# A change to a kernel

A Trainium2 kernel in raw Bass. Each change is traced through the code before it is run; then its result is given, and at the end why.

## The inputs

From the reference program:

~~~python
D_MODEL = 1024
BATCH = 1
SEQ = 256
DEPTH = 1
N_HEADS = 8
QK_NOPE_DIM = 64
QK_ROPE_DIM = 32
V_HEAD_DIM = 64
Q_LORA_RANK = 256
KV_LORA_RANK = 256
ROPE_THETA = 10000.0
ATTN_WIDTH = N_HEADS * V_HEAD_DIM
Q_BLOCK = 128
FOURIER_GROUPS = 8
FOURIER_GROUP_DIM = 64
FOURIER_WIDTH = FOURIER_GROUPS * FOURIER_GROUP_DIM
N_BRANCHES = 2
N_EXPERT_GROUPS = 4
EXPERTS_PER_GROUP = 8
N_EXPERTS = N_EXPERT_GROUPS * EXPERTS_PER_GROUP
TOP_K_INNER = 2
D_EXPERT = 256
N_ADA = 6
EPS = 1e-6
IN_SIZES = (Q_LORA_RANK, KV_LORA_RANK, QK_ROPE_DIM, FOURIER_WIDTH, N_BRANCHES * D_MODEL)
IN_SPLITS = tuple(int(v) for v in np.cumsum(IN_SIZES)[:-1])
IN_COLS = int(sum(IN_SIZES))
DEPTH_2 = 2
GRID_W = 64
CTX_LEN = 256
HEAD_DIM = 64
NA_HEADS = D_MODEL // 2 // HEAD_DIM
NA_WIN_ROWS = 8
NA_WIN_COLS = 16
DIFF_HEAD_DIM = 64
DIFF_V_DIM = 2 * DIFF_HEAD_DIM
DIFF_HEADS = D_MODEL // 2 // DIFF_V_DIM
NA_WIDTH = NA_HEADS * HEAD_DIM
DIFF_QK_WIDTH = DIFF_HEADS * 2 * DIFF_HEAD_DIM
N_MOD = 9
def setup_inputs(seed=0):
    out = dict(first_inputs(seed))
    for name, value in second_inputs(seed + 1).items():
        if name != "x":
            out[name + "_2"] = value
    return out
def setup_inputs(seed=0):
    import zlib
    import numpy as np
    out = dict(_drawn_inputs(seed))
    spreads = {}
    factors = {'g_norm_mix': 8.0,
     'g_q_lat': 8.0,
     'g_kv_lat': 8.0,
     'b_gates': 8.0,
     'g_norm_ffn': 2.821,
     'b_router_group': 6.133,
     'b_router_expert': 8.0,
     'na_rpb_2': 6.134}
    for name, (base, spread) in spreads.items():
        noise = np.random.default_rng([zlib.crc32(name.encode()), seed]).standard_normal(out[name].shape)
        drawn = base * np.exp(spread * noise) if base else spread * noise
        out[name] = __import__('jax').numpy.asarray(drawn.astype(out[name].dtype))
    for name, factor in factors.items():
        out[name] = (out[name] * factor).astype(out[name].dtype)
    return out
~~~

## The kernel

This version passes the check below. Parts that the changes do not touch are left out, as marked.

~~~python
import concourse.bass as bass
from concourse import mybir
from contextlib import ExitStack
import numpy as np
P = 128
D = 1024
KD = D // P
S = 256
TB = S // P
EPS = 1e-6
H1, NOPE, ROPE, VD = 8, 64, 32, 64
QKD = NOPE + ROPE
# ... lines 13 to 16 left out
FU = 256
D_FF = 2816
FF_UNITS = D_FF // FU
# ... lines 20 to 24 left out
PAGE = 2048
SLOTS = 3
# ... lines 27 to 66 left out
GSLOTS = S // P + NG - 1
NUNIT = GSLOTS * NE8
# ... lines 69 to 71 left out
def build(nc, pages, mpages, acts, vecs, mbias, small):
# ... lines 73 to 75 left out
    with ctx:
# ... lines 77 to 83 left out
        raw = sb("raw", [P, SLOTS, PAGE])
        W6 = sb("W6", [P, 2 * SLOTS, PAGE], f32r)
        WH, WL = W6[:, 0:SLOTS, :], W6[:, SLOTS:2 * SLOTS, :]
        mraw = sb("mraw", [P, MSLOTS, PAGE])
        MACC = sb("MACC", [P, 2, 2, FU])
        HT = sb("HT", [P, KD, S])
        CT = sb("CT", [P, KD, S])
        YH = sb("YH", [P, KD, S], f32r)
        YL = sb("YL", [P, KD, S], f32r)
        YC2 = sb("YC2", [P, 2, KD, S], f32r)
        YCH, YCL = YC2[:, 0], YC2[:, 1]
# ... lines 95 to 132 left out
            if len(dims) == 1:
                return v
            return v.rearrange(f"p ({' '.join(names)}) -> p {' '.join(names)}",
                               **{names[i]: dims[i] for i in range(1, len(dims))})
        G = reg(0, 16, S)
        XS = reg(0, KD, S)
        QK = reg(4096, 9, S, parts=QKD)
        POSI = reg(4096, S, parts=QKD).bitcast(i32)
        ANG = reg(4352, 2, S, parts=QKD)
        AK = reg(4864, 2, S, parts=QKD)
        U2 = reg(2048, TB, 2, 512)
        KH = reg(6400, H1, S, parts=QKD)
        KS = reg(8448, S, parts=QKD)
        QS = XR[0:QKD, 0:H1, :]
        BS = reg(5120, 4, 2, S)
        V1 = reg(8448, TB, H1 * VD)
        FT = reg(9472, 4, S)
        CSA = reg(10496, 2, S, parts=QKD)
        P1 = XR[:, 0:4, :].rearrange("p (a b) t -> p a b t", a=2)
        PT1 = XR[:, 4:8, :].rearrange("p (a b) t -> p a b t", a=2)
        PROB1 = [P1[:, 0], P1[:, 1], RT[:].rearrange("p (b t) -> p b t", b=TB)]
        YT = reg(4096, TB, D)
        RW = reg(8192, 8, 80)
        LGT = reg(2048, S, parts=NG + NEXP)
        EM = reg(8832, TB, P)
        ET = RR[:, 9088:9600].rearrange("p (a t) -> p a t", a=2)
        OSH, OSL = RR[:, 9600:9600 + D], RR[:, 2048:2048 + D]
        CWS = reg(10624, GSLOTS, NE8)
        IOTA, TRI, PIDX = CTf[:, 0:P], CTf[:, P:2 * P], CTf[:, 2 * P:2 * P + 1]
        GI = RW[:, 7, 64:64 + GSLOTS].bitcast(i32)
        OH, CW8 = RW[:, 3, 0:TB * NG].rearrange("p (t g) -> p t g", t=TB), RW[:, 3, 16:32].rearrange("p (t e) -> p t e", t=TB)
# ... lines 164 to 171 stand in the diff
        LANDED = {up: n for n, up in enumerate(LAND)}
        def expert_raw(u, part):
            return XRf if (u, part) == (1, 1) else raw[:, LANDED[u, part] % SLOTS, :]
        def expert_in(u, part):
            if (u, part) == (1, 1):
                return sem("expert_page_in_own"), 16
            n = LANDED[u, part]
            return sem(f"expert_page_in_{n % SLOTS}"), 16 * (n // SLOTS + 1)
        BY_VECTOR = [(2, 1)] + [(u, 1) for u in range(3, 36) if u not in MOD_UNITS]
        BY_POOL = [(u, part) for u in range(2, NUNIT) for part in range(2) if (u, part) not in BY_VECTOR]
        def low_done(u, part):
            if (u, part) in EARLY:
                return sem("expert_early_low"), EARLY.index((u, part)) + 1
# ... lines 185 to 194 stand in the diff
            return reg(6144, PAGE) if u % 2 == 0 else XRf if u < 4 * NE8 else reg(4096, PAGE)
        QA = reg(0, 4, S)
        KA = reg(1024, 4, 2 * S)
        VA = reg(3072, NKT, 512)
        P2 = reg(5120, 2, 2, 512)
        PROBA = reg(5120, 4, 512)
        PROBD = [P2[:, 0], P2[:, 1], CTf[:, 0:1024].rearrange("p (m t) -> p m t", m=2)]
        PT2 = reg(7168, 2, NKT, S)
        BT1 = reg(9216, NA_H - BTN, 6, GRID)
        CSB = reg(10368, 2, S)
        MG = XR[:, 4:8, :]
        CG = reg(0, KD, S)
        UU = reg(2048, KD, S + 2)
        VV = reg(4112, KD, S)
        def first_view(buf):
            return buf.rearrange("p (k n) -> p k n", k=KD)
        BY_DVE, BY_PE = (0, 2, 4, 6), (1, 3, 5, 7)
        FIRST = {0: first_view(mraw[:, 0, :]), 2: first_view(mraw[:, 1, :]), 4: reg(6400, KD, FU), 6: reg(8448, KD, FU),
                 1: reg(0, KD, FU), 3: reg(2048, KD, FU), 5: CT[:], 7: first_view(raw[:, SLOTS - 1, :])}
        ROWS = [reg(5376 + FU * j, FU, parts=1) for j in range(4)]
        def bias_of(h):
            return BT0[:, h, :, :] if h < BTN else BT1[:, h - BTN, :, :]
        PS = [ctx.enter_context(nc.psum_tensor(f"bank{b}", [P, 512], f32)) for b in range(8)]
        ACC, GU, MODB, MISC = (0, 1, 2, 3), (4, 5), 6, 7
        slot = [sem(f"page_in_{i}") for i in range(SLOTS)]
        mslot = [sem(f"mod_page_in_{i}") for i in range(MSLOTS)]
        s_hi = sem("page_hi")
        s_lo = sem("page_lo")
        s_page = sem("page_used")
        s_macc = sem("mod_summed")
        s_modp = sem("mod_product")
# ... lines 226 to 232 left out
        s_mhi, s_mlo = sem("expert_page_hi"), sem("expert_page_lo")
# ... lines 234 to 306 left out
        for half in range(2):
            for kind in range(2):
                for q in (2 * half, 2 * half + 1):
                    tile(f"br{'af'[kind]}{q}", 1, ((2, 3), (4, 5))[kind][q % 2:q % 2 + 1], "dve",
                         page=BR_AT + 2 * half + kind if q % 2 else None)
# ... lines 312 to 376 left out
        prev_free, last = {}, {}
# ... lines 378 to 390 left out
        OPERANDS = {"y": (YH, YL), "yc": (YCH, YCL)}
# ... lines 392 to 441 left out
        def _(sp):
# ... lines 443 to 487 left out
            for u in range(NUNIT + 1):
                if u < NUNIT:
                    for part in range(2):
                        if (u, part) != (1, 1) and LANDED[u, part] >= SLOTS:
                            sp.wait_ge(*low_done(*LAND[LANDED[u, part] - SLOTS]))
                        sp.dma_start(expert_raw(u, part), expert_page(u, part)).then_inc(expert_in(u, part)[0], 16)
                if u == 1:
                    first += [group_page(j) for j in range(1, GSLOTS)]
                if u:
                    if u == 2:
                        sp.wait_ge(*low_done(1, 1))
# ... lines 499 to 503 left out
            sp.wait_ge(*low_done(NUNIT - 1, 1))
# ... lines 505 to 525 left out
        def _(pool):
            def rest(p, i=0):
                pool.wait_ge(s_hi, i * SLOTS + (p + 1))
                nc.gpsimd.tensor_tensor(WL[:, p % SLOTS, :], raw[:, p % SLOTS, :], WH[:, p % SLOTS, :].bitcast(f32),
                                        ALU.subtract).then_inc(s_lo, 1)
# ... lines 531 to 535 left out
            p_ = nc.gpsimd
            pool.wait_ge(sem("in_pos"), 32)
            link(p_.tensor_copy(AK[:, 0, :], POSI))
            link(p_.tensor_scalar(ANG[:, 0, :], AK[:, 0, :], INVF[:, 0:1], None, ALU.mult))
            link(p_.tensor_copy(ANG[:, 1, :], ANG[:, 0, :]))
            MAGIC = 1.5 * 2.0 ** 23
            link(p_.tensor_scalar(AK[:, 0, :], ANG[:, 0, :], 1.0 / (2.0 * np.pi), 0.25, ALU.mult, ALU.add))
            link(p_.tensor_scalar(AK[:, 1, :], ANG[:, 1, :], 1.0 / (2.0 * np.pi), None, ALU.mult))
            link(p_.tensor_scalar(AK, AK, MAGIC, None, ALU.add))
            link(p_.tensor_scalar(AK, AK, MAGIC, None, ALU.subtract))
            two_pi = 2.0 * np.pi
            parts = []
            left = two_pi
            for scale in (2.0 ** 5, 2.0 ** 13, 2.0 ** 21):
                part = np.round(left * scale) / scale
                parts.append(float(part))
                left -= part
            parts.append(float(np.float32(left)))
            for part in parts:
                link(p_.tensor_scalar(CSA, AK, -part, None, ALU.mult))
                link(p_.tensor_tensor(ANG, ANG, CSA, ALU.add))
            link(p_.tensor_scalar(ANG[:, 0, :], ANG[:, 0, :], float(np.pi / 2), None, ALU.add))
            PI = float(np.nextafter(np.float32(np.pi), np.float32(0)))
            p_.tensor_scalar(ANG, ANG, PI, -PI, ALU.min, ALU.max).then_inc(sem("ang"), 1)
            def ring(p0, n):
                with pool.Fori(0, n // SLOTS) as i:
                    for q in range(SLOTS):
                        rest(p0 + q, i)
                for p in range(p0 + n // SLOTS * SLOTS, p0 + n):
                    rest(p)
            ring(0, PA["ctx_ff"])
            p_.iota(IOTA, [[1, P]], base=0, channel_multiplier=0, allow_small_or_imprecise_dtypes=True)
            p_.iota(PIDX, [[0, 1]], base=0, channel_multiplier=1, allow_small_or_imprecise_dtypes=True)\
                .then_inc(sem("iota"), 1)
            for u in range(2, NUNIT):
                for part in range(2):
                    if (u, part) not in BY_POOL:
# ... lines 573 to 585 stand in the diff
        @block.tensor
        def _(pe):
            mm = nc.tensor.matmul
            def mm3(out, w, x, start, stop):
                mm(out, w[0], x[0], start=start, stop=False, skip_group_check=True)
                mm(out, w[0], x[1], start=False, stop=False, skip_group_check=True)
                return mm(out, w[1], x[0], start=False, stop=stop, skip_group_check=True)
            def mm3x(out, x, w, start, stop):
                mm(out, x[0], w[0], start=start, stop=False, skip_group_check=True)
                mm(out, x[1], w[0], start=False, stop=False, skip_group_check=True)
                return mm(out, x[0], w[1], start=False, stop=stop, skip_group_check=True)
            def arrived(p, i=0):
                pe.wait_ge(s_lo, i * 2 * UNIT_PAGES + (p + 1))
                return WH[:, p % SLOTS, :], WL[:, p % SLOTS, :]
            def shaped(pair, pattern, **sizes):
                return [x.rearrange(pattern, **sizes) for x in pair]
            def mod_product(m, i=0, nv=1):
                pe.wait_ge(s_macc, i * 2 + (m + 1))
                if m:
                    pe.wait_ge(s_modev, i * 2 + m)
                for b in range(2):
                    for vi in range(nv):
                        last = mm(PS[MODB][:, S + 2 * b + vi:S + 2 * b + vi + 1], MACC[:, m % 2, vi, b * P:(b + 1) * P],
                                  ONES[:, 0:1], start=True, stop=True, skip_group_check=True)
                last.then_inc(s_modp, 1)
            def norm_chunk(n, c):
                ps = opened(pe, f"ss{n}") if c == 0 else bank(f"ss{n}")
                pe.wait_ge(s_sq, NCH * n + c + 1)
                for k in (2 * c, 2 * c + 1):
                    last = mm(ps[:, 0:S], ONES[:], XR[:, k, :], start=(k == 0), stop=(k == KD - 1), skip_group_check=True)
                if c == NCH - 1:
                    last.then_inc(s_tile, 1)
# ... lines 618 to 624 left out
            def tile_page(ps, x, w, high, low):
                for k in range(KD):
                    high(k)
                    for h in range(2):
                        o = ps[:, h * S:(h + 1) * S]
                        mm(o, w(0, k, h), x[0][:, k, :], start=(k == 0 and h == 0), stop=False, skip_group_check=True)
                        mm(o, w(1, k, h), x[0][:, k, :], start=False, stop=False, skip_group_check=True)
                    low(k)
                    for h in range(2):
                        last = mm(ps[:, h * S:(h + 1) * S], w(0, k, h), x[1][:, k, :], start=False, stop=(k == KD - 1),
                                  skip_group_check=True)
                return last
            def linear(p, ps, x, ready=None, k_tiles=KD, wcol=FU, off=0, inc=True):
# ... lines 638 to 648 left out
            Y, YC = (YH, YL), (YCH, YCL)
# ... lines 650 to 705 left out
            def row_sum(j):
                pe.wait_ge(sem(f"first_in_{BY_PE[j]}"), 16)
                for k in range(KD):
                    last = mm(PS[1 + j][0:1, 0:FU], CA[:, k, 0:1], FIRST[BY_PE[j]][:, k, :], start=(k == 0), stop=(k == KD - 1))
                last.then_inc(sem("row_summed"), 1)
            def row_turn(j):
                pe.wait_ge(sem("row_copied") if j < 3 else sem("last_row_copied"), j + 1 if j < 3 else 1)
                for b in range(2):
                    c = S + 2 * BY_PE[j] + b
                    last = mm(PS[MODB][:, c:c + 1], ROWS[j][:, b * P:(b + 1) * P], ONES[0:1, 0:1], start=True, stop=True,
                              skip_group_check=True)
                return last
            def column_sum(j):
                pe.wait_ge(sem("first_summed"), j + 1)
                for b in range(2):
                    c = S + 2 * BY_DVE[j] + b
                    mm(PS[MODB][:, c:c + 1], MACC[:, j // 2, j % 2, b * P:(b + 1) * P], ONES[:, 0:1], start=True, stop=True,
                       skip_group_check=True)
# ... lines 724 to 794 left out
            for t in range(TB):
                ps = opened(pe, f"v{t}")
                for k in range(KL):
                    last = mm3x(ps[:, :], [a[:, KL + k, t * P:(t + 1) * P] for a in YC], [a[:, k, :] for a in w],
# ... lines 799 to 821 left out
            def pv1(h):
# ... lines 823 to 827 left out
                for kb in range(TB):
                    last = mm(ps[o:o + VD, 0:S], V1[:, kb, h * VD:(h + 1) * VD], PT1[:, h % 2, kb, :],
                              start=(kb == 0), stop=(kb == TB - 1), skip_group_check=True)
# ... lines 831 to 863 left out
            for half in range(2):
                for kind, x in ((0, [a[:, 0:4, :] for a in YC]), (1, [a[:, 4:8, :] for a in YC])):
                    if half == 0:
                        pe.wait_ge(*((sem("at_done"), 4), (sem("fo_done"), 2))[kind])
                    for q in (2 * half, 2 * half + 1):
                        ps = opened(pe, f"br{'af'[kind]}{q}")
                        last = linear(BR_AT + 2 * half + kind, ps, x, k_tiles=4, wcol=512, off=(q % 2) * S, inc=(q % 2 == 1))
                        if q % 2 == 0:
                            last.then_inc(s_tile, 1)
                if half == 0:
# ... lines 874 to 888 left out
            def logits():
                ps = opened(pe, "rt")
                for k in range(KD):
                    pe.wait_ge(s_yf, KD + k + 1)
                    last = mm(ps[0:NG + NEXP, 0:S], WRT[:, k, :], XS[:, k, :], start=(k == 0), stop=(k == KD - 1),
                              skip_group_check=True)
# ... lines 895 to 906 left out
            def ranks():
# ... lines 908 to 910 left out
                mm(ps[:, 0:2 * NG], TRI, OH.rearrange("p t g -> p (t g)"), start=True, stop=False, skip_group_check=True)
                mm(ps[:, NG:2 * NG], ONES[:], OH[:, 0, :], start=False, stop=True, skip_group_check=True)
                mm(ps[:, 2 * NG:3 * NG], ONES[:], OH[:, 0, :], start=True, stop=False, skip_group_check=True)
                mm(ps[:, 2 * NG:3 * NG], ONES[:], OH[:, 1, :], start=False, stop=True, skip_group_check=True)\
                    .then_inc(sem("ranked"), 1)
            def gather(j, r):
# ... lines 917 to 923 left out
                for k in range(4):
                    for t in range(TB):
                        last = mm(ps[:, k * P:(k + 1) * P], YT[:, t, (4 * r + k) * P:(4 * r + k + 1) * P], EM[:, t, :],
                                  start=(t == 0), stop=(t == TB - 1), skip_group_check=True)
                last.then_inc(s_gat, 1)
            def aux(j):
                ps = PS[TURN if j == 0 else SPARE]
                if j:
                    pe.wait_ge(s_xl, 2 * j + 2)
                else:
                    pe.wait_ge(sem("comb"), 1)
                for t in range(TB):
                    nc.tensor.transpose(ps[:, t * P:(t + 1) * P], EM[:, t, :], IDENT[:])
                for t in range(TB):
                    last = mm(ps[:, S:S + NE8], EM[:, t, :], CW8[:, t, :], start=(t == 0), stop=(t == TB - 1),
                              skip_group_check=True)
                last.then_inc(s_aux, 1)
            def to_tokens(ps, j, r):
                for b in range(2):
                    k = 2 * r + b
                    mm(ps[:, b * S:(b + 1) * S], OSH[:, k * P:(k + 1) * P], ET[:, j % 2, :], start=True, stop=False,
                       skip_group_check=True)
                    last = mm(ps[:, b * S:(b + 1) * S], OSL[:, k * P:(k + 1) * P], ET[:, j % 2, :], start=False, stop=True,
                              skip_group_check=True)
                return last
            def scatter(j, r):
                if r == 0:
                    pe.wait_ge(s_osl, 2 * (j + 1))
                    pe.wait_ge(s_auxd, 2 * (j + 2))
                else:
                    pe.wait_ge(s_scd, 4 * j + r)
                to_tokens(PS[SPARE], j, r).then_inc(s_sct, 1)
            def last_scatter():
                for r in range(4):
                    if r % 2 == 0:
                        pe.wait_ge(s_osl, 2 * (GSLOTS - 1) + r // 2 + 1)
                    to_tokens(opened(pe, "acc_moe", r), GSLOTS - 1, r).then_inc(s_tile, 1)
# ... lines 961 to 968 stand in the diff
                    if u > 1:
                        pe.wait_ge(s_ghid, u - 1)
                    if u % NE8 == 0:
                        pe.wait_ge(s_xl, 2 * (u // NE8 + 1))
# ... lines 973 to 982 stand in the diff
                if KD - 1 in ks:
                    last.then_inc(s_gu, 1)
            def early_gate_up(u, part):
                ps, x = PS[GATE_UP[u % 2]], (XGH[0], XGL[0])
                if (u, part) == (0, 0):
                    pe.wait_ge(s_xl, 1)
                if u == 0:
# ... lines 990 to 997 stand in the diff
                            pe.wait_ge(s_xl, 2)
                        pe.wait_ge(*low_done(u, part))
                    last = mm3x(ps[:, part * S:(part + 1) * S], [a[:, k, :] for a in x], [w[:, k, :] for w in (hi, lo)],
                                k == 0, k == KD - 1)
                if part:
                    last.then_inc(s_gu, 1)
            def turn_hid(u):
                pe.wait_ge(s_ghid, u + 1)
                pe.wait_ge(s_ght, u)
                if u == 0:
                    pe.wait_ge(s_auxd, 2)
                for j in range(2):
                    last = nc.tensor.transpose(PS[TURN][:, j * P:(j + 1) * P], HID[:, j, :], IDENT[:])
                last.then_inc(s_gturn, 1)
            def down(u):
                pe.wait_ge(s_ght, u + 1)
                pe.wait_ge(sem(f"expert_down_in_{u % 2}"), 16 * (u // 2 + 1))
                if u % NE8 == 0 and u:
                    pe.wait_ge(s_osl, 2 * (u // NE8))
                w = down_page(u)
                for j in range(2):
                    for n in range(2):
                        last = mm(PS[OUT[n]][:, :], HTT[:, j, :], w[:, j * D + n * 512:j * D + n * 512 + 512],
                                  start=(u % NE8 == 0 and j == 0), stop=(u % NE8 == NE8 - 1 and j == 1), skip_group_check=True)
                last.then_inc(s_gdown, 1)
            logits()
            turn_tokens(0)
            turn_logits()
            turn_tokens(1)
            ranks()
            turn_tokens(2)
# ... lines 1029 to 1033 left out
            for u in range(NUNIT):
# ... lines 1035 to 1057 left out
                if u == NUNIT - 3:
                    pe.wait_ge(s_scd, 4 * (GSLOTS - 1))
                    norm(2)
            turn_hid(NUNIT - 1)
            down(NUNIT - 1)
# ... lines 1063 to 1073 left out
            def value(p, ps, x, inc):
                w = shaped(arrived(p), "p (k n) -> p k n", k=KD)
                for t in range(TB):
                    for k in range(KD):
                        last = mm3x(ps[:, t * S:(t + 1) * S], [a[:, k, t * P:(t + 1) * P] for a in x],
# ... lines 1079 to 1094 left out
            for a in range(NA_N + 3):
# ... lines 1096 to 1107 left out
                if a >= 3:
                    b = a - 3
                    h, qb = b // TB, b % TB
                    if qb == 1:
# ... lines 1112 to 1118 left out
                        for kt in range(NKT):
                            last = mm(ps[o:o + HD, 0:S], VA[:, kt, h * HD:(h + 1) * HD], PT2[:, h % 2, kt, :],
                                      start=(kt == 0), stop=(kt == NKT - 1), skip_group_check=True)
# ... lines 1122 to 1149 left out
            def subnorm_sum(t):
                ps = opened(pe, "sssub", t)
                pe.wait_ge(sem("sub_sq"), t + 1)
                for c in range(4):
                    last = mm(ps[:, c:c + 1], XR[:, 2 * t + c // TB, c % TB * P:(c % TB + 1) * P], ONES[:, 0:1],
                              start=True, stop=True, skip_group_check=True)
# ... lines 1156 to 1185 left out
            def subnorm_spread(t):
                pe.wait_ge(sem("sub_diagonal"), t + 1)
                mm(bank("sssub", t)[:, :], ONES[:], RT[:], start=True, stop=True, skip_group_check=True)\
                    .then_inc(sem("sub_spread"), 1)
            def out_half(q, half):
                w = shaped(arrived(PA["aout"] + q), "p (k n) -> p k n", k=KD)
                ps = opened(pe, "aout", q) if half == 0 else bank("aout", q)
                for b in range(2):
                    for k in range(4 * half, 4 * half + 4):
                        if half and q == 0 and b == 0:
# ... lines 1196 to 1198 left out
                if half:
# ... lines 1200 to 1242 left out
        def _(act):
# ... lines 1244 to 1272 left out
            def norm_scaled(n, ks=range(KD)):
# ... lines 1274 to 1277 left out
                for k in ks:
# ... lines 1279 to 1282 left out
            def split(p, i=0):
# ... lines 1284 to 1286 left out
                f(WH[:, p % SLOTS, :], raw[:, p % SLOTS, :], ACT.Copy).then_inc(s_hi, 1)
# ... lines 1288 to 1322 left out
            def row_copy(j):
                act.wait_ge(sem("row_summed"), j + 1)
                f(ROWS[j], PS[1 + j][0:1, 0:FU], ACT.Copy).then_inc(sem("row_copied"), 1)
# ... lines 1326 to 1353 left out
                        last = f(G[:, j, :], ps[:, b * S:(b + 1) * S], ACT.Sigmoid,
                                 bias=V[:, VCOL["b_gates"] + j:VCOL["b_gates"] + j + 1])
                    free(last, f"g{q}")
                    after(G_AT[q])
            gates((0, 1))
            def exp1(h):
                act.wait_ge(sem("mx1"), h + 1)
                ps = bank(f"s{h}")
                for qb in range(TB):
                    c = 4 * (h % 2) + qb
                    last = soft_exp(PROB1[h % 3][:, qb, :], ps[:, qb * S:(qb + 1) * S], ST[:, c:c + 1], ST[:, c + 2:c + 3])
                last.then_inc(sem("exp1"), 1)
            def copy1(h):
                ps = filled(act, f"pt{h}")
                f(PT1[:, h % 2, :, :], ps[:, :].rearrange("p (a t) -> p a t", a=2), ACT.Copy).then_inc(sem("pt1"), 1)
            for h in range(H1 + 2):
                if h < H1:
                    exp1(h)
                if h >= 2:
                    copy1(h - 2)
            act.wait_ge(sem("lam_dot"), 1)
            f(LAMT[:, 2:4], LAMT[:, 0:2], ACT.Exp).then_inc(sem("lam_exp"), 1)
            gates(range(2, 8))
            for q in range(4):
                after(BR_AT + q)
            norm(1, "wout", PA["wout"])
            after(PA["wout"] + 3)
            def state_norm():
                norm_result(3)
                norm_squares(4)
            def expert_split(u, part):
# ... lines 1385 to 1391 stand in the diff
                f(XGH[j % 2][:, 4 * r:4 * r + 4, :], ps[:, :].rearrange("p (k n) -> p k n", k=4), ACT.Copy).then_inc(s_xh, 1)
            def hid_copy(u):
                act.wait_ge(s_gturn, u + 1)
                if u:
                    act.wait_ge(s_gdown, u)
                f(HTT, PS[4][:, 0:2 * P].rearrange("p (j n) -> p j n", j=2), ACT.Copy).then_inc(s_ght, 1)
            def out_copy(j):
                act.wait_ge(s_gdown, NE8 * (j + 1))
                if j:
                    act.wait_ge(s_sct, 4 * j)
                for n in range(2):
                    f(OSH[:, n * 512:(n + 1) * 512], PS[n][:, :], ACT.Copy).then_inc(s_os, 1)
            for a in range(4):
                act.wait_ge(sem("tokens_turned"), a + 1)
                f(YT[:, a // 2, (a % 2) * 512:(a % 2) * 512 + 512], PS[1 + a][:, :], ACT.Copy).then_inc(sem("tokens_copied"), 1)
            routing_exp()
            act.wait_ge(s_page, PA["ctx_ff"])
            gathered_hi(0, 0)
# ... lines 1410 to 1417 stand in the diff
            split_halves(1)
            expert_split(1, 0)
            expert_split(1, 1)
            for u in range(NUNIT):
                if u:
                    hid_copy(u - 1)
                act.wait_ge(s_gu, u + 1)
                if u > 1:
                    act.wait_ge(s_ghid, u - 1)
                f(SIL[:, u % 2, :].rearrange("p (j n) -> p j n", j=2),
                  PS[2 + u % 2][:, :].rearrange("p (j g n) -> p j g n", j=2, g=2)[:, :, 0, :], ACT.Silu).then_inc(s_gsil, 1)
                if u + 2 < NUNIT:
                    expert_split(u + 2, 0)
                    expert_split(u + 2, 1)
                j, e = u // NE8, u % NE8
                if j and e == 0:
                    out_copy(j - 1)
                if j + 1 < GSLOTS and e in (5, 6):
                    gathered_hi(j + 1, e - 5)
                if u == 30:
                    act.wait_ge(s_em, GSLOTS)
                    act.dma_start(CT[:], acts[1]).then_inc(sem("in_ctx"), 16)
                if u == NUNIT - 5:
                    act.wait_ge(sem("in_ctx"), 16)
                    act.wait_ge(s_gdown, 32)
                    norm_squares(2)
                if u == NUNIT - 3:
                    norm_root(2)
                if u == NUNIT - 2:
                    norm_scaled(2, range(0, 3))
                if u == NUNIT - 1:
# ... lines 1449 to 1451 left out
            hid_copy(NUNIT - 1)
# ... lines 1453 to 1464 left out
            def queries(base):
                for q in range(2):
                    free(f(QA[:, 2 * q:2 * q + 2, :], two(filled(act, "qa", q)), ACT.Copy, scale=HD ** -0.5), "qa", q)
                    after(base + q)
            def key_half(nm, i, q, c):
                free(f(KA[:, 2 * q:2 * q + 2, c * S:(c + 1) * S], two(filled(act, nm, i)), ACT.Copy), nm, i)
# ... lines 1471 to 1479 left out
            for a in range(NA_N + 2):
# ... lines 1481 to 1485 left out
                if a >= 2:
# ... lines 1487 to 1489 left out
                    f(PT2[:, h % 2, :, qb * P:(qb + 1) * P], ps[:, :].rearrange("p (a t) -> p a t", a=NKT), ACT.Copy)\
# ... lines 1491 to 1507 left out
            for a in range(DF_N + 2):
# ... lines 1509 to 1514 left out
                if a >= 2:
# ... lines 1516 to 1518 left out
                    f(PT2[:, h % 2, :, qb * P:(qb + 1) * P], ps[:, :].rearrange("p (a t) -> p a t", a=NKT), ACT.Copy)\
# ... lines 1520 to 1534 left out
            for q in range(4):
                free(f(CG[:, 2 * q:2 * q + 2, :], two(filled(act, f"cg{q}")), ACT.Copy), f"cg{q}")
# ... lines 1537 to 1549 left out
        def _(dve):
# ... lines 1551 to 1563 left out
            def mod_sum(m, vectors, i=0):
# ... lines 1565 to 1568 left out
                for k in range(KD):
                    if k:
                        dve.wait_ge(s_mx, i * 2 * (KD - 1) + ((KD - 1) * m + k))
                    for slot_v, vi in enumerate(vectors):
                        part, c = PS[MISC][:, slot_v * FU:(slot_v + 1) * FU], CA[:, k, vi:vi + 1]
# ... lines 1574 to 1580 left out
            def mod_take(m, i=0, nv=1):
                dve.wait_ge(s_modp, i * 2 + (m + 1))
                cols = (lambda x: x[:, bass.ds(i * 4 + 2 * m, 2), 0:nv]) if not isinstance(i, int) else \
                    (lambda x: x[:, 2 * mod_at(m):2 * mod_at(m) + 2, 0:nv])
                v.tensor_tensor(cols(MODT), PS[MODB][:, S:S + 4].rearrange("p (b v) -> p b v", v=2)[:, :, 0:nv], cols(MB),
# ... lines 1586 to 1596 left out
            def norm_low(n, q):
                src, dst, gname, goff, sc, sh, vi = NORMS[n]
                hi, lo = OPERANDS[dst]
                dve.wait_ge(s_yf, KD * n + q + 1)
                v.scalar_tensor_tensor(out=lo[:, q, :], in0=XR[:, q, :], scalar=MODT[:, sh + q, vi:vi + 1],
                                       in1=hi[:, q, :].bitcast(f32), op0=ALU.add, op1=ALU.subtract).then_inc(s_y, 1)
# ... lines 1603 to 1615 left out
            def norm_tiles(n, ks, low=True):
                src, dst, gname, goff, sc, sh, vi = NORMS[n]
                for k in ks:
# ... lines 1619 to 1621 left out
                    if k >= 2 and low and dst in OPERANDS:
                        norm_low(n, k - 2)
            def split(x, pair, k):
                link(v.tensor_copy(pair[0][:, k, :], x))
                return v.tensor_tensor(pair[1][:, k, :], x, pair[0][:, k, :].bitcast(f32), ALU.subtract)
# ... lines 1627 to 1640 left out
            def ff_pass(name, between=()):
# ... lines 1642 to 1644 left out
                def unit(u, i, vectors):
                    U = u0 + u
                    for j in range(2):
# ... lines 1648 to 1656 left out
                        v.tensor_tensor(HL[:, j, :], hid, HH[:, j, :].bitcast(f32), ALU.subtract).then_inc(s_hid, 1)
# ... lines 1658 to 1672 left out
            for j, m in enumerate(BY_DVE):
# ... lines 1674 to 1676 left out
                part = PS[MISC][:, 0:FU]
# ... lines 1678 to 1694 left out
            v.tensor_copy(ROWS[3], PS[4][0:1, 0:FU]).then_inc(sem("last_row_copied"), 1)
# ... lines 1696 to 1710 left out
            for half in range(2):
                name = ("q", "kv")[half]
                ps = filled(dve, name)
                for t in range(2):
                    g = vec(("g_q", "g_kv")[half], t)
                    o = ps[:, t * S:(t + 1) * S]
                    last = v.scalar_tensor_tensor(out=o, in0=o, scalar=g, in1=RT[:, half * S:(half + 1) * S],
                                                  op0=ALU.mult, op1=ALU.mult)
                link(last)
                k = slice(2 * half, 2 * half + 2)
                split(two(ps), OPERANDS["yc"], k).then_inc(sem("lat_n"), 1)
                dve.wait_ge(sem("lat_n"), half + 1)
# ... lines 1723 to 1729 left out
            def sines(t):
                ps = filled(dve, f"qh{t}")
                scale = float(QKD) ** -0.5
                k = slice(2 * t, 2 * t + 2)
# ... lines 1734 to 1738 left out
            def turned(t):
                ps, k = filled(dve, f"rot{t}"), slice(2 * t, 2 * t + 2)
# ... lines 1741 to 1801 left out
            for t in range(2):
                free(split(two(filled(dve, "fs", t)), OPERANDS["yc"], slice(4 + 2 * t, 6 + 2 * t)), "fs", t)
# ... lines 1804 to 1807 left out
            link(v.tensor_tensor(LAMT[:, 4:5], LAMT[:, 2:3], LAMT[:, 3:4], ALU.subtract))
# ... lines 1809 to 1813 left out
            hi, lo = OPERANDS["y"]
            for half in range(2):
                for q in (2 * half, 2 * half + 1):
                    ps, k = filled(dve, f"bra{q}"), slice(2 * q, 2 * q + 2)
                    free(v.tensor_tensor(G[:, k, :], two(ps), G[:, k, :], ALU.mult), f"bra{q}")
                for q in (2 * half, 2 * half + 1):
                    ps, k = filled(dve, f"brf{q}"), slice(2 * q, 2 * q + 2)
                    link(v.tensor_tensor(two(ps), two(ps), G[:, 8 + 2 * q:10 + 2 * q, :], ALU.mult))
                    link(v.tensor_tensor(two(ps), two(ps), G[:, k, :], ALU.add))
                    link(v.tensor_copy(hi[:, k, :], two(ps)))
                    v.tensor_tensor(lo[:, k, :], two(ps), hi[:, k, :].bitcast(f32), ALU.subtract).then_inc(sem("merged"), 1)
                    dve.wait_ge(sem("merged"), q + 1)
                    free(v.memset(ST[:, 29:30], 0.0), f"brf{q}")
                if half == 0:
# ... lines 1828 to 1859 left out
            link(v.tensor_tensor(ge, LG[:, :, 0:NG], over(gm, NG), ALU.subtract))
# ... lines 1861 to 1889 left out
            link(v.tensor_tensor(begin, end, many, ALU.subtract))
# ... lines 1891 to 1915 left out
            v.tensor_tensor(RW[:, 1, 8:10], m2, m1, ALU.subtract).then_inc(sem("rt_d2"), 1)
# ... lines 1917 to 1922 left out
            link(v.tensor_tensor(w2, w1, RW[:, 1, 8:10], ALU.mult))
            link(v.tensor_tensor(w1, w1, gp, ALU.mult))
            link(v.tensor_tensor(w2, w2, gp, ALU.mult))
            link(v.tensor_tensor(oh1, oh1, over(w1, NE8), ALU.mult))
            link(v.tensor_tensor(oh2, oh2, over(w2, NE8), ALU.mult))
            v.tensor_tensor(oh1, oh1, oh2, ALU.add).then_inc(sem("comb"), 1)
            def gathered_lo(j, r):
                dve.wait_ge(s_xh, 2 * j + r + 1)
                ps = PS[3] if j == 0 and r == 1 else PS[5]
                k = slice(4 * r, 4 * r + 4)
                v.tensor_tensor(XGL[j % 2][:, k, :], ps[:, :].rearrange("p (k n) -> p k n", k=4),
                                XGH[j % 2][:, k, :].bitcast(f32), ALU.subtract).then_inc(s_xl, 1)
            def aux_copy(j):
                dve.wait_ge(s_aux, j + 1)
                ps = PS[4 if j == 0 else 5]
                v.tensor_copy(ET[:, j % 2, :], ps[:, 0:S]).then_inc(s_auxd, 1)
                v.tensor_copy(CWS[:, j, :], ps[:, S:S + NE8]).then_inc(s_auxd, 1)
            def add_tokens(j, r):
                dve.wait_ge(s_sct, 4 * j + r + 1)
                for b in range(2):
                    k = 2 * r + b
                    last = v.scalar_tensor_tensor(out=HT[:, k, :], in0=PS[5][:, b * S:(b + 1) * S],
                                                  scalar=MODT[:, ADA + 40 + k, 0:1], in1=HT[:, k, :], op0=ALU.mult, op1=ALU.add)
                last.then_inc(s_scd, 1)
            def out_low(j):
                if j:
                    dve.wait_ge(s_sct, 4 * j)
                for n in range(2):
                    half = slice(n * 512, (n + 1) * 512)
                    dve.wait_ge(s_os, 2 * j + n + 1)
                    v.tensor_tensor(OSL[:, half], PS[n][:, :], OSH[:, half].bitcast(f32), ALU.subtract).then_inc(s_osl, 1)
# ... lines 1954 to 1971 stand in the diff
            aux_copy(0)
            expert_low(1, 0)
            expert_low(1, 1)
            for u in range(NUNIT):
                j, e = u // NE8, u % NE8
                dve.wait_ge(s_gsil, u + 1)
                if u:
                    dve.wait_ge(s_gturn, u)
                if e == 0:
                    dve.wait_ge(s_auxd, 2 * (j + 1))
                v.scalar_tensor_tensor(out=HID, in0=SIL[:, u % 2, :].rearrange("p (j n) -> p j n", j=2), scalar=CWS[:, j, e:e + 1],
                                       in1=PS[2 + u % 2][:, :].rearrange("p (j g n) -> p j g n", j=2, g=2)[:, :, 1, :],
                                       op0=ALU.mult, op1=ALU.mult).then_inc(s_ghid, 1)
                if u == 0:
                    mod_sum(20, (0,))
                if u in MOD_UNITS:
                    k = MOD_UNITS.index(u)
                    vectors = (0,) if k < MOE_ADA else (1, 2)
                    mod_sum(MOD_AT["moe"] + k, vectors)
                    mod_take(MOD_AT["moe"] + k - 1, 0, len(vectors))
                if j and e == 0:
                    out_low(j - 1)
                if j and 1 <= e <= 4:
                    if e == 1 and j == 1:
                        dve.wait_ge(s_modev, (ADA + 48) // 2)
                    add_tokens(j - 1, e - 1)
                if j + 1 < GSLOTS:
                    if e == 4:
                        onehot(j + 1)
                    elif e in (5, 6):
                        gathered_lo(j + 1, e - 5)
# ... lines 2003 to 2006 left out
                if u == NUNIT - 3:
                    norm_head(2)
                if u == NUNIT - 2:
                    norm_tiles(2, range(0, 5), low=False)
                if u == NUNIT - 1:
                    norm_tiles(2, range(5, KD), low=False)
# ... lines 2013 to 2092 left out
            def normd(a):
# ... lines 2094 to 2098 left out
                v.scalar_tensor_tensor(out=prob[:, 0, :], in0=prob[:, 0, :], scalar=ST[:, c + 2:c + 3],
                                       in1=prob[:, 1, :], op0=ALU.mult, op1=ALU.subtract)\
                    .then_inc(sem("pn3"), 1)
            for a in range(DF_N + 4):
# ... lines 2103 to 2106 left out
                if a == 1:
                    split(XR[:, 0:4, :], OPERANDS["y"], slice(0, 4)).then_inc(sem("na_split"), 1)
# ... lines 2109 to 2112 left out
            for t in range(2):
                k, root = slice(2 * t, 2 * t + 2), ST[:, 16 + 4 * t:20 + 4 * t]
# ... lines 2115 to 2124 left out
                split(MG[:, k, :], OPERANDS["y"], slice(4 + 2 * t, 6 + 2 * t)).then_inc(sem("sub_norm"), 1)
# ... lines 2126 to 2156 left out
            for q in range(4):
                ps = filled(dve, "cb", q)
                k = slice(2 * q, 2 * q + 2)
                hi, lo = OPERANDS["yc"]
                link(v.tensor_tensor(two(ps), two(ps), VV[:, k, :], ALU.mult))
                link(v.tensor_copy(hi[:, k, :], two(ps)))
                v.tensor_tensor(lo[:, k, :], two(ps), hi[:, k, :].bitcast(f32), ALU.subtract).then_inc(sem("bv_done"), 1)
# ... lines 2164 to 2172 left out
def _page_k(w):
    k, n = w.shape
    return w.reshape(k // P, P, n // FU, FU).transpose(2, 1, 0, 3).reshape(n // FU, P, PAGE)
def _ff_pages(g, u, d):
    n = g.shape[1] // FU
    gu = np.stack([g.reshape(KD, P, n, 2, P), u.reshape(KD, P, n, 2, P)], axis=4)
    gu = gu.transpose(2, 3, 1, 0, 4, 5).reshape(n, 2, P, PAGE)
    dn = d.reshape(n, 2, P, D).transpose(0, 2, 1, 3).reshape(n, 1, P, PAGE)
# ... lines 2181 to 2183 left out
def kernel(**inputs):
# ... lines 2185 to 2187 left out
    pg = np.zeros((NPAGES, P, PAGE), np.float32)
    def put(name, x, at=0, width=PAGE):
# ... lines 2190 to 2201 left out
    for i, key in enumerate(("w_branch_attn", "w_branch_fourier")):
        w = a[key][0].reshape(4, P, 2, 512).transpose(2, 1, 0, 3).reshape(2, P, PAGE)
        put("br", w, at=2 * i)
    put("wout", _page_k(a["w_out"][0]))
    def ff(name, units):
        put(name, units.reshape(-1, P, PAGE))
# ... lines 2208 to 2222 left out
    put("cin", np.concatenate([np.stack([cg, hh], 1).reshape(8, P, PAGE), bg]))
# ... lines 2224 to 2287 left out
~~~

## The check

Each version is built for the chip and then run in the instruction-level simulator with its race detector on. The run must end, and the outputs must be finite and agree with the reference within bounds. A version can fail by a data race, a semaphore race, a deadlock, NaN or inf, wrong values, a read of memory that it has not written, or a refusal by the build. The simulator fills memory that was never written with NaN and refuses most reads of bytes that still belong to an earlier tile.

## Change 1, to the kernel above

~~~diff
--- before.py
+++ after.py
@@ -164,8 +164,8 @@
         HID = MSK[:].rearrange("p (j n) -> p j n", j=2)
         HTT = WRT[:].rearrange("p k n -> p (k n)")[:, 0:2 * P].rearrange("p (j n) -> p j n", j=2)
         XRf = XR[:].rearrange("p k t -> p (k t)")
-        PAIRH = [W6[:, 0:2, :], W6[:, 4:6, :]]
-        PAIRL = [W6[:, 2:4, :].rearrange("p a (k n) -> p a k n", k=KD), YC2]
+        PAIRH = [W6[:, a:a + 2, :].rearrange("p a n -> p (a n)") for a in (0, 4)]
+        PAIRL = [W6[:, 2:4, :].rearrange("p a n -> p (a n)"), YC2.rearrange("p a k n -> p (a k n)")]
         XGH, XGL = ([x[:, 4 * a:4 * a + 4, :].rearrange("p k (h n) -> p (k h) n", h=2) for a in range(2)] for x in (YH, YL))
         EARLY = [(u, part) for u in range(2) for part in range(2)]
         LAND = [(u, part) for u in range(NUNIT) for part in range(2) if (u, part) != (1, 1)]
@@ -185,10 +185,16 @@
             if (u, part) in BY_VECTOR:
                 return sem("expert_vector_low"), BY_VECTOR.index((u, part)) + 1
             return s_mlo, BY_POOL.index((u, part)) + 1
+        def half_unit(pair, part):
+            return pair.rearrange("p (k a n) -> p k a n", k=KD, a=2)[:, :, part, :]
+        def tiled(x):
+            return x.rearrange("p (k n) -> p k n", n=FU)
+        def high_part(u, part):
+            return half_unit(PAIRH[u % 2], part)
         def low_parts(u, part):
             if u == NUNIT - 1 and part == 0:
                 return [x[:, 4:8, :] for x in (YH, YL)]
-            return [PAIRL[u % 2][:, part, 4 * h:4 * h + 4, :] for h in range(2)]
+            return [half_unit(PAIRL[u % 2], part)[:, 4 * h:4 * h + 4, :] for h in range(2)]
         def low_of(u, part, k):
             return low_parts(u, part)[k // 4][:, k % 4, :]
         def down_page(u):
@@ -573,13 +579,13 @@
                         continue
                     pool.wait_ge(s_mhi, 2 * u + part + 1)
                     if u < NUNIT - 1:
-                        p_.tensor_tensor(PAIRL[u % 2][:, part].rearrange("p k n -> p (k n)"), expert_raw(u, part),
-                                         PAIRH[u % 2][:, part, :].bitcast(f32), ALU.subtract).then_inc(s_mlo, 1)
+                        p_.tensor_tensor(half_unit(PAIRL[u % 2], part), tiled(expert_raw(u, part)),
+                                         high_part(u, part).bitcast(f32), ALU.subtract).then_inc(s_mlo, 1)
                         continue
                     for h, low in enumerate(low_parts(u, part)):
-                        half = slice(h * PAGE // 2, (h + 1) * PAGE // 2)
-                        last = p_.tensor_tensor(low.rearrange("p k n -> p (k n)"), expert_raw(u, part)[:, half],
-                                                PAIRH[u % 2][:, part, half].bitcast(f32), ALU.subtract)
+                        half = slice(h * KD // 2, (h + 1) * KD // 2)
+                        last = p_.tensor_tensor(low, tiled(expert_raw(u, part))[:, half],
+                                                high_part(u, part)[:, half].bitcast(f32), ALU.subtract)
                     last.then_inc(s_mlo, 1)
             pool.wait_ge(s_gu, NUNIT)
             ring(PA["ctx_ff"], RPAGES - PA["ctx_ff"])
@@ -961,8 +967,7 @@
             def gate_up(u, ks):
                 ps, x = PS[GATE_UP[u % 2]], (XGH[u // NE8 % 2], XGL[u // NE8 % 2])
                 out = ps[:, :].rearrange("p (a n) -> p a n", a=2)
-                hi = PAIRH[u % 2].rearrange("p a (k n) -> p k a n", k=KD)
-                lo = PAIRL[u % 2].rearrange("p a k n -> p k a n")
+                hi, lo = (x[u % 2].rearrange("p (k n) -> p k n", k=KD) for x in (PAIRH, PAIRL))
                 if 0 in ks:
                     for part in range(2):
                         pe.wait_ge(*low_done(u, part))
@@ -973,10 +978,10 @@
                 for k in ks:
                     xh, xl = (a[:, k, :] for a in x)
                     if u < NUNIT - 1:
-                        last = mm3x(out, (xh, xl), [w[:, k, :, :] for w in (hi, lo)], k == 0, k == KD - 1)
+                        last = mm3x(ps[:, :], (xh, xl), [w[:, k, :] for w in (hi, lo)], k == 0, k == KD - 1)
                     else:
-                        mm(out, xh, hi[:, k, :, :], start=(k == 0), stop=False, skip_group_check=True)
-                        mm(out, xl, hi[:, k, :, :], start=False, stop=False, skip_group_check=True)
+                        mm(ps[:, :], xh, hi[:, k, :], start=(k == 0), stop=False, skip_group_check=True)
+                        mm(ps[:, :], xl, hi[:, k, :], start=False, stop=False, skip_group_check=True)
                         for part in range(2):
                             last = mm(out[:, part, :], xh, low_of(u, part, k), start=False, stop=(k == KD - 1),
                                       skip_group_check=True)
@@ -990,8 +995,7 @@
                     pe.wait_ge(sem("expert_first_half_low"), part + 1)
                 else:
                     pe.wait_ge(*low_done(u, part))
-                hi = PAIRH[u][:, part, :].rearrange("p (k n) -> p k n", k=KD)
-                lo = PAIRL[u][:, part]
+                hi, lo = high_part(u, part), half_unit(PAIRL[u], part)
                 for k in range(KD):
                     if (u, k) == (0, KD // 2):
                         if part == 0:
@@ -1385,7 +1389,7 @@
                 act.wait_ge(*expert_in(u, part))
                 if u > 1:
                     act.wait_ge(s_gu, u - 1)
-                f(PAIRH[u % 2][:, part, :], expert_raw(u, part), ACT.Copy).then_inc(s_mhi, 1)
+                f(high_part(u, part), tiled(expert_raw(u, part)), ACT.Copy).then_inc(s_mhi, 1)
             def gathered_hi(j, r):
                 act.wait_ge(s_gat, 2 * j + r + 1)
                 ps = PS[3] if j == 0 and r == 1 else PS[5]
@@ -1410,8 +1414,8 @@
             def split_halves(part):
                 act.wait_ge(*expert_in(0, part))
                 for half in range(2):
-                    cols = slice(half * PAGE // 2, (half + 1) * PAGE // 2)
-                    f(PAIRH[0][:, part, cols], expert_raw(0, part)[:, cols], ACT.Copy)\
+                    ks = slice(half * KD // 2, (half + 1) * KD // 2)
+                    f(high_part(0, part)[:, ks], tiled(expert_raw(0, part))[:, ks], ACT.Copy)\
                         .then_inc(s_mhi if half else sem("expert_first_half_high"), 1)
             split_halves(0)
             gathered_hi(0, 1)
@@ -1954,18 +1958,18 @@
             gathered_lo(0, 0)
             def low_halves(part):
                 for half in range(2):
-                    cols, ks = slice(half * PAGE // 2, (half + 1) * PAGE // 2), slice(half * KD // 2, (half + 1) * KD // 2)
+                    ks = slice(half * KD // 2, (half + 1) * KD // 2)
                     if half == 0:
                         dve.wait_ge(sem("expert_first_half_high"), part + 1)
                     else:
                         dve.wait_ge(s_mhi, part + 1)
-                    v.tensor_tensor(PAIRL[0][:, part, ks].rearrange("p k n -> p (k n)"), expert_raw(0, part)[:, cols],
-                                    PAIRH[0][:, part, cols].bitcast(f32), ALU.subtract)\
+                    v.tensor_tensor(half_unit(PAIRL[0], part)[:, ks], tiled(expert_raw(0, part))[:, ks],
+                                    high_part(0, part)[:, ks].bitcast(f32), ALU.subtract)\
                         .then_inc(sem("expert_early_low") if half else sem("expert_first_half_low"), 1)
             def expert_low(u, part):
                 dve.wait_ge(s_mhi, 2 * u + part + 1)
-                v.tensor_tensor(PAIRL[u % 2][:, part].rearrange("p k n -> p (k n)"), expert_raw(u, part),
-                                PAIRH[u % 2][:, part, :].bitcast(f32), ALU.subtract).then_inc(low_done(u, part)[0], 1)
+                v.tensor_tensor(half_unit(PAIRL[u % 2], part), tiled(expert_raw(u, part)),
+                                high_part(u, part).bitcast(f32), ALU.subtract).then_inc(low_done(u, part)[0], 1)
             low_halves(0)
             gathered_lo(0, 1)
             low_halves(1)
~~~

### Trace

1. Hunks in order.
   - Hunk 1 flattens `PAIRH` (W6 pages 0-1 and 4-5) and `PAIRL` (W6 pages 2-3, and `YC2`) to 4096 columns.
   - Hunk 2 adds `half_unit`, `tiled` and `high_part`, and `low_parts` now uses `half_unit`.
   - Hunk 3 changes the Pool subtractions (raw, PAIRH, PAIRL, `s_mlo`).
   - Hunks 4 and 5 change `gate_up` operands in banks 2 and 3.
   - Hunk 6 changes the views in `early_gate_up`.
   - Hunks 7 and 8 change the ScalarE splits (`s_mhi`, `expert_first_half_high`).
   - Hunk 9 changes the VectorE low parts.
   - No semaphore count or wait changes.

2. Index arithmetic. The old view put `part` at columns part*2048 + k*256 + n. The new one, `"p (k a n) -> p k a n"` with k=8 and a=2, puts it at k*512 + part*256 + n. `tiled(raw)` is k*256 + n, shape [128, 8, 256], and matches `half_unit` at [128, 8, 256]. The element (k, part, n) is the same one for writer and reader. In `gate_up`, `hi[:, k, :]` is 512 columns with part 0 first, and the output `ps[:, :]` is 512 fp32, one bank. The old `out` view "p (a n)" had the same order. The product is unchanged.

3. Are the views buildable? `W6[:, a:a+2, :]` covers adjacent pages, so "p a n -> p (a n)" merges. `YC2` is [P, 2, 8, 256] and merges to 4096. The old code already called `PAIRL[u % 2].rearrange(...)` with `YC2` as the object, so the call without `[:]` is valid. Elementwise operands are three-dimensional in SBUF, and the Pool ones name no PSUM. The outputs stay f32r and the high inputs are bitcast to f32. The slice `h * KD // 2` gives 0:4 and 4:8. These close.

4. Early units: does unit 0 touch pages sooner than before? `split_halves(0)` half 0 writes k 0..3 at columns 0-255, 512-767, 1024-1279 and 1536-1791, all in W6 page 0. Half 1 reaches page 1. ScalarE has waited on `s_page` at `PA["ctx_ff"]`, so the earlier pages are used. `early_gate_up` reads k 0..3 after `expert_first_half_low` and then `low_done`; the half sets match. For unit 1, `YC2` is written in stripes by `expert_low(1, 0)` and `expert_low(1, 1)`, which together cover the same bytes as before. Those VectorE writes follow routing, which follows the branch products that read YC. Closed.

5. Reuse between units: ScalarE waits `s_gu >= u - 1` before writing `high_part(u, part)`. For u=20 that is 19, meaning units 0..18 are done, and unit 18 was the last on parity 0. Pool and VectorE follow through `s_mhi >= 2u + part + 1`, 41 and 42 for u=20. Both parts of a unit share the parity, so interleaving within the pair is covered.

6. Last unit. GSLOTS = 256/128 + 4 - 1 = 5, NUNIT = 40, so u=39 has parity 1 and `PAIRL[1]` is `YC2`. For part 0, `low_parts` returns `YH[:, 4:8]` and `YL[:, 4:8]`, free because group 4 uses the 0:4 halves. For part 1 it returns `half_unit(PAIRL[1], 1)`. Before the change that was `YC2[:, 1]`, exactly `YCL`. Now k sits at column k*512 + 256 of `YC2`:
   - k=0 at 256 is `YCH[:, 1]`
   - k=1 at 768 is `YCH[:, 3]`
   - k=2 at 1280 is `YCH[:, 5]`
   - k=3 at 1792 is `YCH[:, 7]`
   - k=4..7 are the odd tiles of `YCL`

   Who else writes `YCH` while unit 39 is pending?

7. Norm 2 starts early. ScalarE runs `if u == NUNIT - 2: norm_scaled(2, range(0, 3))`, and VectorE runs `norm_tiles(2, range(0, 5), low=False)`. `norm_low` shows the scheme: after `s_yf` reaches KD*n + q + 1, it forms `lo` from `XR` and `hi[:, q, :]`, so the high tile is produced by the step behind `s_yf`. The row `NORMS[2]` and the body of `norm_scaled` are left out. The printed lines still point to `YC`: `YH` and `YL` hold the group 4 tokens and unit 39's part 0 low, `low=False` postpones exactly the low half, and part 0 of the last unit alone was moved away from where `YCH` lies. The old layout thus kept `YCH` free and `YCL` busy. Hence `norm_scaled(2, range(0, 3))` writes `YCH[:, 0..2]`.

8. Is the write of `YCH[:, 1]` ordered against unit 39? ScalarE at loop index 38 has waited `s_gu >= 39`, which covers units 0..38. Unit 39's increment makes 40, awaited only at loop index 39. VectorE's feeding tiles at index 38 follow `s_gsil >= 39`, again nothing of unit 39. Pool's low for (39, 1) waits `s_mhi >= 80`, incremented by `expert_split(39, 1)` in ScalarE's index 37; no wait on its result by ScalarE or VectorE at index 38 is printed. TensorE reads `low_of(39, 1, 0)`, which is `YCH[:, 1]`, after `low_done(39, 1)`.

9. Could an unprinted wait in `norm_scaled` close it? A wait for unit 39 inside it would be pointless for the old layout, and the old split into `range(0, 3)` at 38 and the rest at 39 shows that the early tiles precede that point. The remaining tiles, 3, 5 and 7, come at index 39 after `s_gu >= 40`; that wait closes them. So tile 1 alone is exposed: the Pool write and the TensorE read on one side, the ScalarE write on the other.

10. Even tiles: `YCH[:, 0]` and `YCH[:, 2]` belong to part 0 stripes, unused by unit 39. Their last readers were unit 37's matmuls, counted by `s_gu = 38`, which ScalarE passed. Closed. `low_parts(39, 0)` keeps its YH/YL tiles, and `low_of` picks h=k//4, k%4 as the writer does.

11. Weighing. The arithmetic of the interleave is consistent and the early and middle units are ordered. The fault is at the tail: the low part 1 of unit 39 now lies across `YCH`, whose tile 1 norm 2 fills without waiting for unit 39. Wrong values could follow in either direction, but the unordered pair exists regardless of timing, so the race detector should report first. The remaining doubt is the unprinted destination of norm 2. The forecast is a data race.

Verdict before the run: it fails with a data race (chance of passing: 8 in 100).

### Result

The version failed with a data race.

~~~text
RaceCondition: Single-core race (core 0)
WRITE(YC2) without proper synchronization with prior op READ(YC2) which is PE instruction #2733, but this WRITE is only synchronized with PE instructions through #2725.
Prior Instruction I-5310 :  PE Matmult out=[dt.float32@bank3_set+256:[[512, 128], [1, 256]]] in=[dt.float32r@YC2_set+256:[[4096, 128], [1, 256]], dt.float32r@YH_set:[[2048, 128], [1, 128]]] start_tensor_calc=False stop_tensor_calc=False tile_size=(128, 128) tile_position=(0, 0) 
Current Instruction I-14067 : ACT Activation wait:S[norm_scaled]>=18 out=[dt.float32r@YC2_set+256:[[4096, 128], [1, 256]]] in=[dt.float32@XR_set+256:[[2048, 128], [1, 256]], dt.float32@MODT_set+131:[[416, 128], [1, 1]], 1, 0] func=ActivationFunctionType.Identity  update:S[norm_result]++1
~~~

## Trying a fix

Steps 6, 8 and 9 found it: `YC2_set+256` is `YCH[:, 1]`, read as `low_of(39, 1, 0)` by PE #2733 into bank 3 and written by `norm_scaled`, ordered only through PE #2725. Unit 39's part 1 needs `YCL` back; a new wait would delay norm 2.

~~~diff
--- before.py
+++ after.py
@@ -195,4 +195,6 @@
             if u == NUNIT - 1 and part == 0:
                 return [x[:, 4:8, :] for x in (YH, YL)]
+            if u == NUNIT - 1:
+                return [YCL[:, 4 * h:4 * h + 4, :] for h in range(2)]
             return [half_unit(PAIRL[u % 2], part)[:, 4 * h:4 * h + 4, :] for h in range(2)]
         def low_of(u, part, k):
~~~

Pool and TensorE both take the last low part from `low_parts`, so writer and reader move to `YCL` together, with four 256-column tiles per half. `YCL` now held both parts of unit 37, but `s_gu >= 38` before `expert_split(39, 1)` covers both. Norm 2's early tiles then meet only unit 37's finished stripes. Each half keeps its shape and no count changes. The remaining risk is an unprinted tail access that the first race hid. Chance of passing: 93 in 100.

The patched version passed the check.

The run confirms that unit 39's part 1 low no longer meets norm 2's early tiles and that no further fault was hidden in this check; the patched version was not run on a chip. The patch cures the fault: Pool and TensorE both move to `YCL`, with no wait added. It gives up the interleaved layout for this one low part, which `gate_up` already read part by part. The printed lines show no other place to mend.

## Why change 1 failed

A write by one engine needs synchronization with every earlier read of its bytes by another engine; this is what the message reports missing for these two instructions. Before the change no wait did that here: unit 39's part 1 low was `YC2[:, 1]`, apart from `YCH`, and part 0 had its exception. A chip would be exposed as well: the Trainium skill's architecture page says engines run in parallel, ordered only by semaphores, and calls unsynced access to the same memory a real hazard. Wrong values there: not run.

The trace in hindsight. The forecast was right. Steps 6 and 8 decided the case and hold. Steps 7 and 9 rested on the left-out `NORMS[2]` and the body of `norm_scaled`; the failing run bears out both for tile 1. The Pool write that step 9 also exposed is not named by the message; it is likely unordered too, and the patched version moves it to `YCL` with the read. Step 10's clearing of tiles 0 and 2 agrees with the repair, which moves part 1 alone.

To carry over. When a buffer's layout is interleaved, recompute which bytes each special case at the loop's end now covers, and compare them with every other access to those bytes that no wait orders against it, such as an early writer of the half that was free before. An exception made for one part may have relied on the other part staying in its own half.
